# A change to a kernel

A Trainium2 kernel in raw Bass. Each change is traced through the code before it is run; then its result is given, and at the end why.

## The inputs

From the reference program:

~~~python
D_MODEL = 1024
BATCH = 1
SEQ = 256
DEPTH = 2
GRID_W = 64
CTX_LEN = 256
N_MIXERS = 2
HEAD_DIM = 64
DA_HEADS = D_MODEL // (2 * HEAD_DIM)
NA_HEADS = D_MODEL // HEAD_DIM
NA_WIN_ROWS = 8
NA_WIN_COLS = 16
D_FF = ((8 * D_MODEL + 3 * 256 - 1) // (3 * 256)) * 256
ROPE_THETA = 10000.0
Q_BLOCK = 128
EPS = 1e-6
DEPTH_2 = 1
D_CONV = D_MODEL
CONV_WIDTH = 3
MLA_HEADS = 8
QK_NOPE = 128
QK_ROPE = 64
V_HEAD = 128
Q_LORA = 256
KV_LORA = 128
MEM_LEN = 256
MEM_HEADS = 4
MEM_HEAD_DIM = D_MODEL // MEM_HEADS
N_EXPERTS = 16
EXPERT_FF = 1024
CAPACITY_FACTOR = 2
IN_COLS = 3 * D_CONV + Q_LORA + KV_LORA + QK_ROPE + 2 * D_MODEL
_drawn_inputs = setup_inputs
def setup_inputs(seed=0):
    out = dict(first_inputs(seed))
    for name, value in second_inputs(seed + 1).items():
        if name != "x":
            out[name + "_2"] = value
    return out
def setup_inputs(seed=0):
    import zlib
    import numpy as np
    out = dict(_drawn_inputs(seed))
    spreads = {}
    factors = {'norm_mix': 2.88,
     'da_lambda_q1': 4.303,
     'da_lambda_k1': 8.0,
     'da_subln': 3.575,
     'na_rpb': 8.0,
     'norm_mix_g_2': 2.962,
     'conv_b_2': 5.307,
     'q_norm_g_2': 8.0,
     'kv_norm_g_2': 8.0,
     'b_gate_2': 5.979,
     'norm_mem_g_2': 8.0,
     'norm_memkv_g_2': 8.0,
     'norm_moe_g_2': 3.894,
     'norm_final_g_2': 2.828}
    for name, (base, spread) in spreads.items():
        noise = np.random.default_rng([zlib.crc32(name.encode()), seed]).standard_normal(out[name].shape)
        drawn = base * np.exp(spread * noise) if base else spread * noise
        out[name] = __import__('jax').numpy.asarray(drawn.astype(out[name].dtype))
    for name, factor in factors.items():
        out[name] = (out[name] * factor).astype(out[name].dtype)
    return out
~~~

## The kernel

This version passes the check below. Parts that the changes do not touch are left out, as marked.

~~~python
from contextlib import ExitStack
import itertools
import numpy as np
import concourse.bass as bass
from concourse import mybir
F32 = mybir.dt.float32
I32 = mybir.dt.int32
U32 = mybir.dt.uint32
ALU = mybir.AluOpType
ACT = mybir.ActivationFunctionType
AX = mybir.AxisListType
P = 128
D = 1024
KC = D // P
CTX = 256
LAT = 256
# ... lines 17 to 34 left out
UNIT = KC * P
# ... lines 36 to 39 left out
DOUBLE = 2 * UNIT
WIDE = FC // 2 * P
PLAIN, PLAIN_IN = 6, 2
# ... lines 43 to 59 left out
    def __init__(self, name, weights, units, chunks, owner, width=UNIT, share=None, halves=0, plain=0, paired=False,
                 closes=None, skip=None):
        self.name, self.weights, self.units, self.chunks, self.owner, self.width = (
            name, weights, units, chunks, owner, width)
# ... lines 64 to 81 left out
def plan():
# ... lines 83 to 108 left out
    unit = chunk = a = d = k = pairs = 0
    for s in stages:
        s.u0, s.c0, s.a0, s.d0, s.k0 = unit, chunk, a, d, k
# ... lines 112 to 129 left out
        self.eng, self.sem, self.n = eng, sem, 0
# ... lines 131 to 134 left out
def diffusion_moe_kernel(nc, t, out):
    st = plan()
    ctx = ExitStack()
    with ctx:
        def sb(name, shape, dt=F32):
            return ctx.enter_context(nc.sbuf_tensor(name, shape, dt))
        def sem(name):
            return ctx.enter_context(nc.semaphore(name))
        ring_all = sb("ring", [P, SLOTS * WIDE + UNIT])
        ring = ring_all[:, 0:SLOTS * WIDE].rearrange("p (s n) -> p s n", s=SLOTS)
# ... lines 145 to 167 left out
        ps = ctx.enter_context(nc.psum_tensor("ps", [P, 8, 512], F32))
# ... lines 169 to 205 left out
        weight_sums = {
# ... lines 207 to 276 left out
        early = [big[:, j * DOUBLE:(j + 1) * DOUBLE] for j in range(6)]
# ... lines 278 to 333 left out
        s_used = sem("unit_used")
# ... lines 335 to 366 left out
        s_ropeD = sem("rotation_used")
        s_conv = sem("conv_ready")
        s_sel = sem("first_choices")
# ... lines 370 to 375 stand in the diff
        s_pq = sem("products_of_sums")
        s_p1sb = sem("first_product_in_sbuf")
        s_up = sem("up_of_pair")
# ... lines 379 to 410 left out
        s_pair = sem("choice_of_pair")
# ... lines 412 to 442 left out
        for n, (name, src, dst, nk, T, g, inv, m) in enumerate(norms):
# ... lines 444 to 446 left out
            later = name in ("n1l", "n2l")
# ... lines 448 to 509 left out
        def pair_bank(s, m):
            return 3 * ((m + (s.name in ("qk0", "down1"))) % 2)
# ... lines 512 to 523 left out
        def order(s, m):
            return s.m0 + m - s.plain
# ... lines 526 to 536 left out
        def _(sp):
            sp.dma_start(cols[:, :], t["cols"]).then_inc(s_mem, 16)
            sp.dma_start(memT, t["memT"]).then_inc(s_mem, 16)
            def stream(src, u0, off, n, width):
                full = n // SLOTS if n > 3 * SLOTS and u0 >= SLOTS else 0
                def load(i, j):
                    s = (u0 + j) % SLOTS
                    if u0 + j >= SLOTS or not isinstance(i, int):
                        sp.wait_ge(s_used, i * SLOTS + (u0 + j - SLOTS + 1))
# ... lines 546 to 552 left out
            def early_units(a, b):
                for j in range(a, b):
                    sp.dma_start(early[j], experts["down"][4 * (j % 2) + j // 2]).then_inc(s_early, 16)
            for s in st.values():
                if s.name == "memo":
                    sp.wait_ge(s_used, st["mix"].u0 + 8)
# ... lines 559 to 577 left out
            def last_units(i, base, pair):
                for h in range(2):
                    for e in range(2):
                        n = base + 22 + e
                        if h == 0:
                            sp.wait_ge(s_used, i * 24 + (u0 + n - EXPERT_SLOTS + 1))
# ... lines 584 to 587 left out
            def pair_units(i, base, pair, parts, last=False):
                for part, name in enumerate(parts):
                    for j in range(8):
# ... lines 591 to 595 left out
                        if base + n >= EXPERT_SLOTS:
                            sp.wait_ge(s_used, i * 24 + (u0 + base + n - EXPERT_SLOTS + 1))
                        elif at == 0:
                            sp.wait_ge(s_used, st["mla"].u0 + 8)
                        elif at == 1:
                            sp.wait_ge(s_osb, JOBS["mla"][3])
                        elif 2 <= at < 8:
                            sp.wait_ge(s_used, ring_needs[at - 2][0])
                        elif at == 8:
                            sp.wait_ge(s_part, NORM["nmoe"]["n"] + 1)
                        elif at == 9:
# ... lines 607 to 609 left out
                        elif at == EXPERT_SLOTS - 1:
# ... lines 611 to 613 left out
            pair_units(0, -AHEAD, 0, ("gate", "up"))
            with sp.Fori(0, NE // 2 - 2) as i:
                pair_units(i, 16 - AHEAD, 1, ("gate", "up", "down"))
            pair_units(NE // 2 - 2, 16 - AHEAD, 1, ("gate", "up", "down"), last=True)
# ... lines 618 to 625 left out
        def _(pool):
# ... lines 627 to 639 left out
            pool.wait_ge(s_used, st["down0h"].u0)
# ... lines 641 to 648 left out
                        bass.AP(rpb_copies.tensor, (rr - r + 7) * RPB_C + 15,
                                [[table - 1, GRID_W], [RPB_R * RPB_C, HEADS], [1, GRID_W]])).then_inc(s_bias, 16)
            bias0 = COL["b_gate"][0]
# ... lines 652 to 658 stand in the diff
            pool.wait_ge(s_osb, JOBS["mem"][3])
            pool.dma_start(own, t["own"]).then_inc(s_tab, 16)
            pool.wait_ge(s_scat, 1)
            pool.dma_start(grow, bass.AP(t["final2"].tensor, 0, [[0, P], [1, D]])).then_inc(s_grow, 16)
        @block.tensor
        def _(pe):
# ... lines 665 to 673 left out
            def bank_free(s, i, c, per=0):
# ... lines 675 to 678 left out
                elif s.owner == "AD":
                    base, sm = (s.a0, s_freeA) if c % 2 == 0 else (s.d0, s_freeD)
                    pe.wait_ge(sm, i * (per // 2) + (base + c // 2 - 2 + 1))
                elif s.owner == "A":
# ... lines 683 to 687 left out
            def computed(s, c, mm):
                if s.raises(c)[0] == "used":
                    mm.then_inc(s_used, s.share[1])
                else:
                    mm.then_inc(s_chunk, 1)
            def rows(s, rhs, T, nk=KC, per_chunk=1, ready=None, between=None, straight=False):
                kper = nk // per_chunk
                rest = s.units % SLOTS if s.units > 3 * SLOTS and not straight else s.units
                if rest < 4 and between and s.units > rest:
                    rest += SLOTS
                def unit(i, j):
                    c, part = j // per_chunk, j % per_chunk
                    landed(s.u0, i, j)
                    if part == 0:
                        bank_free(s, i, c, SLOTS // per_chunk)
                    for k in range(kper):
                        kk = part * kper + k
                        if ready and j < per_chunk:
                            pe.wait_ge(ready[0], ready[1] + kk)
                        mm = pe.matmul(ps[:, bank(s, c), 0:T], ring[:, slot(s.u0, j), k * P:(k + 1) * P], rhs(kk),
                                       start=kk == 0, stop=kk == nk - 1)
                    mm.then_inc(s_used, 1)
# ... lines 710 to 719 left out
            def seven(s, ready=None, between=None, lead=True):
                T1, T2, T3, T4 = token_sums[s.name]
                def product(m, dst, weights, tokens, first=True, last=True):
                    for k in range(4):
                        mm = pe.matmul(dst, weights[:, k * P:(k + 1) * P], tokens(k), start=first and k == 0,
                                       stop=last and k == 3)
                    return mm
                def parts(m):
                    b = pair_bank(s, m)
                    gate, up = ring[:, slot(s.u0, 2 * m), 0:UNIT], ring[:, slot(s.u0, 2 * m + 1), 0:UNIT]
                    return gate, up, ps[:, b, 0:LAT], ps[:, b + 1, 0:LAT], ps[:, b + 1, LAT:TOK], ps[:, b + 2, 0:LAT], \
                        ps[:, b + 2, LAT:TOK]
                def first(m):
                    gate, up, p1, p6, p7, p4, p5 = parts(m)
                    landed(s.u0, 0, 2 * m)
                    if m >= 2:
                        pe.wait_ge(s_freeA, s.a0 + m - 1)
                    elif s.plain:
                        pe.wait_ge(s_freeD, s.d0)
                    else:
                        pe.wait_ge(s_freeA, s.a0)
                    for k in range(4):
                        if m == 0 and ready:
                            pe.wait_ge(ready[0], ready[1] + k)
                        mm = pe.matmul(p1, gate[:, k * P:(k + 1) * P], xn[:, k, 0:CTX], start=k == 0, stop=False,
                                       skip_group_check=True)
                    mm.then_inc(s_p1, 1)
                def second(m):
                    gate, up, p1, p6, p7, p4, p5 = parts(m)
                    pe.wait_ge(s_p1sb, order(s, m) + 1)
                    for k in range(4, KC):
                        if m == 0 and ready:
                            pe.wait_ge(ready[0], ready[1] + k)
                        mm = pe.matmul(p1, gate[:, k * P:(k + 1) * P], xn[:, k, 0:CTX], start=False, stop=k == KC - 1,
                                       skip_group_check=True)
                    mm.then_inc(s_p2, 1)
                def others(m):
                    gate, up, p1, p6, p7, p4, p5 = parts(m)
                    S1, S2, S4 = weight_sums[s.name][m % 2]
                    landed(s.u0, 0, 2 * m + 1)
                    if m == s.plain:
                        pe.wait_ge(s_tsum, 2 * list(token_sums).index(s.name) + 1)
                    pe.wait_ge(s_wsum, order(s, m) + 1)
# ... lines 763 to 765 left out
                    if m == s.plain:
                        pe.wait_ge(s_tsum, 2 * list(token_sums).index(s.name) + 2)
                    product(m, p7, up[:, 0:512], lambda k: T3[:, k, :]).then_inc(s_pq, 1)
# ... lines 769 to 774 left out
                    mm.then_inc(s_pq, 1)
                def last(m):
                    gate, up, p1, p6, p7, p4, p5 = parts(m)
                    S1, S2, S4 = weight_sums[s.name][m % 2]
                    pe.wait_ge(s_up, order(s, m) + 1)
                    for k in range(4):
                        mm = pe.matmul(p5, S4[:, k * P:(k + 1) * P], xn[:, 4 + k, lat], start=False, stop=k == 3,
                                       skip_group_check=True)
                    mm.then_inc(s_used, 2)
# ... lines 784 to 793 left out
                if s.plain:
                    early, late = slice(0, CTX), lat
# ... lines 796 to 802 left out
                    plain(1, 1, late).then_inc(s_used, 2)
# ... lines 804 to 817 left out
            def seven_narrow(s, tokens, ready, clear, between=None):
                T1, T2, T3, T4 = token_sums[s.name]
                early, later = slice(0, P), slice(P, LAT)
                tsums = 2 * list(token_sums).index(s.name)
                def product(dst, weights, moving, first=True, last=True):
                    for k in range(4):
                        mm = pe.matmul(dst, weights[:, k * P:(k + 1) * P], moving(k), start=first and k == 0,
                                       stop=last and k == 3, skip_group_check=not (first and last))
                    return mm
                def parts(m):
                    b = pair_bank(s, m)
                    gate, up = ring[:, slot(s.u0, 2 * m), 0:UNIT], ring[:, slot(s.u0, 2 * m + 1), 0:UNIT]
                    return gate, up, ps[:, b, 0:P], ps[:, b + 1, 0:P], ps[:, b + 1, P:LAT], ps[:, b + 2, 0:P], \
                        ps[:, b + 2, P:LAT]
                def first(m):
                    gate, up, p1, p6, p7, p4, p5 = parts(m)
                    landed(s.u0, 0, 2 * m)
                    if m >= 2:
                        pe.wait_ge(s_freeA, s.a0 + m - 1)
                    else:
                        pe.wait_ge(s_freeD, clear[m])
                    for k in range(4):
                        if m == 0:
                            pe.wait_ge(ready[0], ready[1] + k)
                        mm = pe.matmul(p1, gate[:, k * P:(k + 1) * P], tokens[:, k, early], start=k == 0, stop=False,
                                       skip_group_check=True)
                    mm.then_inc(s_p1, 1)
                def second(m):
                    gate, up, p1, p6, p7, p4, p5 = parts(m)
                    pe.wait_ge(s_p1sb, order(s, m) + 1)
                    for k in range(4, KC):
                        if m == 0:
                            pe.wait_ge(ready[0], ready[1] + k)
                        mm = pe.matmul(p1, gate[:, k * P:(k + 1) * P], tokens[:, k, early], start=False,
                                       stop=k == KC - 1, skip_group_check=True)
                    mm.then_inc(s_p2, 1)
                def others(m):
                    gate, up, p1, p6, p7, p4, p5 = parts(m)
                    S1, S2, S4 = weight_sums[s.name][m % 2]
                    landed(s.u0, 0, 2 * m + 1)
                    pe.wait_ge(s_wsum, order(s, m) + 1)
                    if m == 0:
                        pe.wait_ge(s_freeD, s.d0)
                        pe.wait_ge(s_tsum, tsums + 1)
                    product(p6, S2, lambda k: T2[:, k // 2, k % 2, :])
                    if m == 0:
                        pe.wait_ge(s_tsum, tsums + 2)
                    product(p7, up[:, 0:512], lambda k: T3[:, k // 2, k % 2, :]).then_inc(s_pq, 1)
                    if m >= 2:
                        pe.wait_ge(*later_done(s, m - 2))
                    product(p4, up[:, 512:UNIT], lambda k: T4[:, k // 2, k % 2, :])
                    product(p5, S1, lambda k: T1[:, k // 2, k % 2, :], first=False, last=False).then_inc(s_pq, 1)
                def last(m):
                    gate, up, p1, p6, p7, p4, p5 = parts(m)
                    S4 = weight_sums[s.name][m % 2][2]
                    pe.wait_ge(s_up, order(s, m) + 1)
                    product(p5, S4, lambda k: tokens[:, 4 + k, later], first=False).then_inc(s_used, 2)
# ... lines 875 to 887 left out
            def seven_down(s, between):
                def tokens_of(half, sl):
                    return lambda k: hid[:, 11 * half + k, sl]
                early, late = slice(0, CTX), lat
                def product(dst, weights, tokens, first=True, last=True):
                    for k in range(11):
                        mm = pe.matmul(dst, weights(k), tokens(k), start=first and k == 0, stop=last and k == 10,
                                       skip_group_check=not (first and last))
                    return mm
                def unit(m, j):
                    return lambda k: ring[:, slot(s.u0, 4 * m + j), k * P:(k + 1) * P]
                def sums(name):
                    return lambda k: down_sum(name, k)
                def first(m):
                    b = pair_bank(s, m)
                    landed(s.u0, 0, 4 * m)
                    if m < 2:
                        pe.wait_ge(s_freeA, s.a0 - 1 + m)
                        pe.wait_ge(s_freeD, s.d0 - 1 + m)
                    else:
                        pe.wait_ge(*later_done(s, m - 2))
                    product(ps[:, b, 0:LAT], unit(m, 0), tokens_of(0, early), last=False).then_inc(s_p1, 1)
                def second(m):
                    b = pair_bank(s, m)
                    landed(s.u0, 0, 4 * m + 1)
                    if m == 0:
                        pe.wait_ge(s_freeD, s.d0)
                    pe.wait_ge(s_p1sb, order(s, m) + 1)
                    product(ps[:, b, 0:LAT], unit(m, 1), tokens_of(1, early), first=False).then_inc(s_p2, 1)
# ... lines 917 to 919 left out
                def others(m):
                    b = pair_bank(s, m)
                    pe.wait_ge(s_wsum, order(s, m) + 1)
                    product(ps[:, b + 1, 0:LAT], sums("S2"), sums("T2"))
                    product(ps[:, b + 1, LAT:TOK], unit(m, 2), sums("T3")).then_inc(s_pq, 1)
                    product(ps[:, b + 2, LAT:TOK], sums("S1"), sums("T1"), first=False, last=False).then_inc(s_pq, 1)
                    if m == 0:
                        second(1)
                    pe.wait_ge(s_up, order(s, m) + 1)
                    product(ps[:, b + 2, LAT:TOK], sums("S4"), tokens_of(1, late), first=False).then_inc(s_used, 4)
# ... lines 930 to 933 left out
                second(0)
                between(1)
                for m in range(3):
                    if m == 0:
                        pe.wait_ge(s_tsum, tsums + 1)
                    fourth(m)
                    if m == 0:
                        pe.wait_ge(s_tsum, tsums + 2)
                    elif m == 1:
                        first(2)
                    else:
                        second(2)
                    others(m)
            def narrow_down(s, before):
                T1, T2, T3, T4 = token_sums[s.name]
                early, later = slice(0, P), slice(P, LAT)
                tsums = 2 * list(token_sums).index(s.name)
                def product(dst, weights, moving, first=True, last=True):
                    for k in range(11):
                        mm = pe.matmul(dst, weights(k), moving(k), start=first and k == 0, stop=last and k == 10,
                                       skip_group_check=not (first and last))
                    return mm
                def tokens_of(half, sl):
                    return lambda k: hid[:, 11 * half + k, sl]
                def unit(m, j):
                    return lambda k: ring[:, slot(s.u0, 4 * m + j), k * P:(k + 1) * P]
                def sums(v):
                    return lambda k: v[:, k, :]
                def first(m):
                    landed(s.u0, 0, 4 * m)
                    if m < 2:
                        pe.wait_ge(s_freeA, before.a1 - 1 + m)
                        pe.wait_ge(s_freeD, before.d1 - 1 + m)
                    else:
                        pe.wait_ge(*later_done(s, m - 2))
                    product(ps[:, pair_bank(s, m), 0:P], unit(m, 0), tokens_of(0, early), last=False).then_inc(s_p1, 1)
                def second(m):
                    landed(s.u0, 0, 4 * m + 1)
                    pe.wait_ge(s_p1sb, order(s, m) + 1)
                    product(ps[:, pair_bank(s, m), 0:P], unit(m, 1), tokens_of(1, early),
                            first=False).then_inc(s_p2, 1)
                def others(m):
                    b = pair_bank(s, m)
# ... lines 977 to 1007 stand in the diff
                    pe.wait_ge(s_mrows, n)
                for c in range(2):
                    for j in range(4):
# ... lines 1011 to 1027 left out
            def tokens(s, lhs, order, after=None, inside=None):
                seen = -1
                for c, (g, q) in enumerate(order):
# ... lines 1031 to 1044 left out
            def norm_sums(name):
# ... lines 1046 to 1048 left out
                for k in range(nk):
                    o = 32 * (k % 4)
                    pe.wait_ge(s_sqL if N["later"] else s_sqA, N["s0"] + k + 1)
# ... lines 1052 to 1084 left out
            def first_heads(s):
# ... lines 1086 to 1106 left out
                for c in range(4):
                    part(c, range(4, KC)).then_inc(s_used, 1)
            def halved(s, rhs, nk, between):
                n = s.halves
                parts = s.units // n
                for j in range(2 * n):
                    c = j % n
                    bank_free(s, 0, j)
                    for part in range(parts):
# ... lines 1116 to 1120 left out
                        if j >= n:
                            mm.then_inc(s_used, 1)
# ... lines 1123 to 1126 left out
            def attention(name):
# ... lines 1128 to 1148 left out
                def values(j):
                    J = jobs[j]
# ... lines 1151 to 1242 left out
            def groups_of_columns(first, last, between=None):
# ... lines 1244 to 1271 left out
                def sums(G):
                    low, high, x, p1, p6, p7, p4, p5 = parts(G)
                    name = groups[G][0]
                    T1, T2, T3, T4 = tile_sums[name]
                    S1, S2, S4 = group_weight_sums[G % 2]
# ... lines 1277 to 1292 left out
                def last_product_of(G):
                    low, high, x, p1, p6, p7, p4, p5 = parts(G)
                    S4 = group_weight_sums[G % 2][2]
                    pe.wait_ge(s_gup, G + 1)
                    for k in range(4):
                        mm = pe.matmul(p5, x(4 + k, 1), S4[:, k], start=False, stop=k == 3, skip_group_check=True)
                        if k == 0:
                            mm.then_inc(s_used, 2)
                        elif k == 2:
                            mm.then_inc(s_used, 2)
# ... lines 1303 to 1329 left out
            pe.wait_ge(s_freeA, st["win"].a1)
            rows(st["winr"], lambda k: x2n[:, k, :], LAT)
            pe.wait_ge(s_freeD, st["win"].d1)
# ... lines 1333 to 1360 left out
            pe.transpose(ps[:, 6, 0:P], ident, ident).then_inc(s_used, 1)
# ... lines 1362 to 1458 left out
            def product(i, base, part, lhs, ahead=False):
                for kk in range(4):
# ... lines 1461 to 1475 left out
                    for a in range(2):
                        k = 2 * kk + a
                        for e in range(2):
# ... lines 1479 to 1482 left out
                            if a and not ahead and base + 8 * part + 2 * kk + e >= 0:
                                mm.then_inc(s_used, 1)
# ... lines 1485 to 1565 left out
        def _(act):
# ... lines 1567 to 1688 left out
            def pair_out(j):
                J = jobs[j]
# ... lines 1691 to 1694 left out
            def turned(j):
                J = jobs[j]
# ... lines 1697 to 1778 left out
            for k in range(6):
                if k == 2:
                    act.wait_ge(*later_done(st["down0"], 0))
                    first_half(st["down0"], 2)
                    act.wait_ge(s_pq, 2 * order(st["down0"], 2) + 1)
# ... lines 1784 to 1808 left out
            for m in range(st["down1"].chunks // 2):
                if m >= 2:
                    act.wait_ge(*later_done(st["down1"], m - 2))
# ... lines 1812 to 1829 left out
            for m in range(s.chunks // 2):
# ... lines 1831 to 1833 left out
                act.wait_ge(s_p2, order(s, m) + 1)
                act.activation(u[:, PLAIN_IN + 2 * m, 0:P], ps[:, pair_bank(s, m), 0:P], ACT.Copy).then_inc(s_freeA, 1)
# ... lines 1836 to 1850 left out
            for g in range(2):
                for later in (1, 0):
                    act.wait_ge(s_zt, 2 * g + 2 - later)
# ... lines 1854 to 1879 left out
            def pair_steps(i, pair, base, last=False):
                act.wait_ge(s_used, i * 24 + (base + 8))
# ... lines 1882 to 1888 left out
                else:
                    act.wait_ge(s_used, i * 24 + (base + 24))
# ... lines 1891 to 1913 left out
        def _(dve):
# ... lines 1915 to 1997 left out
            def mod_products(a, b):
                for n in range(a, b):
                    half, k = n // 8, n % 8
                    sums = mod_sums(half // 2, half % 2)
# ... lines 2002 to 2029 left out
            def gated_half(s, j, l, part):
                chunk_ready(dve, s, 0, j)
                c, later = KC - s.halves + j % s.halves, j // s.halves
# ... lines 2033 to 2051 left out
            def sum_tokens(s, shifted):
                T1, T2, T3, T4 = token_sums[s.name]
                b11, b12, b21, b22 = xn[:, 0:4, 0:CTX], xn[:, 0:4, lat], xn[:, 4:8, 0:CTX], xn[:, 4:8, lat]
# ... lines 2055 to 2058 left out
                dve.tensor_tensor(T4, b21, T2, ALU.subtract).then_inc(s_tsum, 1)
                if s.plain:
                    dve.wait_ge(s_used, s.u0 + 2)
                dve.tensor_tensor(T3, b22, b12, ALU.subtract).then_inc(s_tsum, 1)
            def sum_weights(s, m, beside=None):
                S1, S2, S4 = weight_sums[s.name][m % 2]
                units = []
                for n in (2 * m, 2 * m + 1):
                    dve.wait_ge(s_land[(s.u0 + n) % SLOTS], 16 * ((s.u0 + n) // SLOTS + 1))
                    units.append(ring[:, (s.u0 + n) % SLOTS, 0:UNIT])
                gate, up = units
                if m >= 2:
                    dve.wait_ge(s_used, s.u0 + 2 * (m - 1))
                link(dve.tensor_tensor(S1, up[:, 0:512], up[:, 512:UNIT], ALU.add))
                link(dve.tensor_tensor(S2, S1, gate[:, 0:512], ALU.subtract))
                if beside:
                    beside()
                dve.tensor_tensor(up[:, 0:512], gate[:, 0:512], up[:, 0:512], ALU.subtract)
                dve.tensor_tensor(S4, gate[:, 512:UNIT], S2, ALU.subtract).then_inc(s_wsum, 1)
            def pair_halves(s, m, scale=None):
# ... lines 2079 to 2083 left out
                dve.wait_ge(s_p1sb, order(s, m) + 1)
                dve.wait_ge(s_pq, 2 * (order(s, m)) + 1)
# ... lines 2086 to 2089 left out
                dve.wait_ge(s_pq, 2 * (order(s, m)) + 2)
                return plus, ps[:, b + 2, :], half
            def pair_sums(s, c0, n, mods):
                for m in range(s.chunks // 2):
                    scale = pair_scale(s, m)
                    plus, p, half = pair_halves(s, m, scale if scale < 1 else None)
                    up = qk[:, c0 + 2 * m + 1, :].rearrange("p (a t) -> p a t", a=2)
# ... lines 2097 to 2100 left out
                    dve.wait_ge(s_used, s.u0 + 2 * (m + 1))
# ... lines 2102 to 2104 left out
            def pair_products(s, beside):
# ... lines 2106 to 2108 left out
                for m in range(1, FC):
                    mods = 0 if m in (4, 13) else 1
                    plus, p, half = pair_halves(s, m)
                    up = hid[:, m, :].rearrange("p (a t) -> p a t", a=2)
# ... lines 2113 to 2118 left out
                    dve.wait_ge(s_used, s.u0 + 2 * (m + 1))
# ... lines 2120 to 2123 left out
                    dve.wait_ge(s_up, order(s, m) + 1)
                    dve.tensor_tensor(hid[:, m, :], hid[:, m, :], silu_out[:, m % 2, :], ALU.mult).then_inc(s_freeD, 1)
            def down_products(s):
                b11, b12, b21, b22 = (hid[:, 11 * i:11 * i + 11, sl] for i in (0, 1) for sl in (slice(0, CTX), lat))
                T1, T2, T3, T4 = (down_sums[n][0][1]
                              for n in ("T1", "T2", "T3", "T4"))
                def weights(m):
                    units = []
                    for n in range(4 * m, 4 * m + 4):
                        dve.wait_ge(s_land[(s.u0 + n) % SLOTS], 16 * ((s.u0 + n) // SLOTS + 1))
                        units.append(ring[:, (s.u0 + n) % SLOTS, :].rearrange("p (k c) -> p k c", k=11))
                    a11, a12, a21, a22 = units
# ... lines 2136 to 2140 left out
                    link(parts("S1", lambda k: a21[:, k], lambda k: a22[:, k], ALU.add))
                    S1 = down_sums["S1"][0][1]
                    link(parts("S2", lambda k: S1[:, k], lambda k: a11[:, k], ALU.subtract))
                    dve.tensor_tensor(a21, a11, a21, ALU.subtract)
                    (s4, (k4, s4b)), (s2, (k2, s2b)) = [(v[0][1], v[1]) for v in (down_sums["S4"], down_sums["S2"])]
                    dve.tensor_tensor(s4, a12[:, 0:k4], s2[:, 0:k4], ALU.subtract)
                    dve.tensor_tensor(s4b[:, 0:k2 - k4], a12[:, k4:k2], s2[:, k4:k2], ALU.subtract)
                    dve.tensor_tensor(s4b[:, k2 - k4:11 - k4], a12[:, k2:11], s2b, ALU.subtract).then_inc(s_wsum, 1)
                def gated(c, later, src):
                    return dve.scalar_tensor_tensor(halves[:, later, c, :], src, mod[:, 0, 40 + c, later:later + 1],
                                                    halves[:, later, c, :], ALU.mult, ALU.add)
                dve.wait_ge(s_freeD, s.d0)
                dve.wait_ge(s_used, s.u0)
                link(dve.tensor_tensor(T1, b12, b11, ALU.subtract))
                link(dve.tensor_tensor(T2, b22, T1, ALU.subtract))
                dve.tensor_tensor(T4, b21, T2, ALU.subtract).then_inc(s_tsum, 1)
                dve.wait_ge(s_mred, len(MOD_GROUPS))
                dve.tensor_tensor(T3, b22, b12, ALU.subtract).then_inc(s_tsum, 1)
                weights(0)
                summed = tail[:, 0:TOK]
                for m in range(3):
                    b, half = pair_bank(s, m), second_sum[:, m % 2, :]
                    dve.wait_ge(s_p1sb, order(s, m) + 1)
                    dve.wait_ge(s_pq, 2 * order(s, m) + 1)
                    link(dve.tensor_tensor(half, ps[:, b + 1, 0:LAT], half, ALU.add))
                    link(dve.tensor_tensor(third_sum, ps[:, b + 1, LAT:TOK], half, ALU.add))
                    dve.wait_ge(s_pq, 2 * order(s, m) + 2)
# ... lines 2168 to 2170 left out
                    dve.wait_ge(s_up, order(s, m) + 1)
                    gated(2 * m + 1, 0, summed[:, 0:CTX])
                    gated(2 * m + 1, 1, summed[:, CTX:TOK])
                    dve.wait_ge(s_p2, order(s, m) + 1)
                    gated(2 * m, 0, ps[:, b, 0:LAT])
                    if m == 0:
                        mod_finish(5)
                    dve.wait_ge(s_used, s.u0 + 4 * (m + 1))
                    link(dve.tensor_tensor(half, ps[:, b + 2, LAT:TOK], half, ALU.add))
# ... lines 2180 to 2197 stand in the diff
                                      for sl in (slice(0, P), slice(P, LAT)))
                T1, T2, T3, T4 = token_sums[s.name]
# ... lines 2200 to 2208 stand in the diff
                                                    ALU.mult, ALU.add)
                for m in range(s.chunks // 2):
                    b, (half, third) = pair_bank(s, m), narrow_parts(s, m)
                    dve.wait_ge(s_p1sb, order(s, m) + 1)
# ... lines 2213 to 2218 stand in the diff
                                      third.unsqueeze(1).to_broadcast([P, 2, P]), ALU.add).then_inc(s_up, 1)
                    dve.wait_ge(s_up, order(s, m) + 1)
# ... lines 2221 to 2227 stand in the diff
                    for k in (2 * m, 2 * m + 1):
# ... lines 2229 to 2235 stand in the diff
                                  ALU.mult).then_inc(s_freeD, 1)
            def moved_product(s, m):
                up = moved[2 + m % 2]
                dve.wait_ge(s_silu, m + 1)
                dve.wait_ge(s_freeD, s.d0 + 2 * m + 2)
                dve.scalar_tensor_tensor(hid[:, m, 0:LAT], up[:, 0:LAT], up[:, LAT:LAT + 1], silu_out[:, m % 2, 0:LAT],
                                         ALU.add, ALU.mult).then_inc(s_hid, 1)
            def sum_narrow_tokens(s, X, ready):
                T1, T2, T3, T4 = token_sums[s.name]
                b11, b12, b21, b22 = [X[:, 4 * h:4 * h + 4, q * P:(q + 1) * P].rearrange("p (a b) n -> p a b n", a=2)
                                      for h in range(2) for q in range(2)]
                dve.wait_ge(ready[0], ready[1] + 3)
                link(dve.tensor_tensor(T1, b12, b11, ALU.subtract))
                dve.wait_ge(ready[0], ready[1] + 7)
# ... lines 2250 to 2256 stand in the diff
                link(dve.tensor_tensor(half, ps[:, b + 1, 0:P], half, ALU.add))
                link(dve.tensor_tensor(third, ps[:, b + 1, P:LAT], half, ALU.add))
                dve.wait_ge(s_pq, 2 * order(s, m) + 2)
# ... lines 2260 to 2265 stand in the diff
            def narrow_products(s):
                for m in range(s.chunks // 2):
                    at = hid[:, PLAIN // 2 + m, 0:LAT]
                    narrow_halves(s, m, at)
                    def product():
                        dve.wait_ge(s_gsilu, FC + m)
                        dve.wait_ge(s_up, order(s, m) + 1)
                        dve.tensor_tensor(at, at, silu_out[:, m % 2, 0:LAT], ALU.mult).then_inc(s_freeD, 1)
                    if m + 2 < s.chunks // 2:
                        sum_weights(s, m + 2, product)
# ... lines 2276 to 2282 stand in the diff
                    n = x.shape[1]
                    a, b = ropet[:, 2 * (c % 2), 0:n, :], ropet[:, 2 * (c % 2) + 1, 0:n, :]
                    rot = ps[:, rope_bank(c), 0:n * LAT].rearrange("p (n t) -> p n t", n=n)
# ... lines 2286 to 2296 left out
            def normalise(j):
# ... lines 2298 to 2302 left out
                if J["da"]:
                    sums = J["sums"]
                    link(dve.reciprocal(r[:, 1:2], asum[:, 2 * bf + 1:2 * bf + 2]))
                    link(dve.scalar_tensor_tensor(r[:, 0:1], sums, neg_lam, r[:, 1:2], ALU.mult, ALU.mult))
# ... lines 2307 to 2311 left out
            def outs(j):
                J = jobs[j]
# ... lines 2314 to 2320 left out
            def attention(name, beside=None):
# ... lines 2322 to 2417 left out
            sum_weights(st["k1"], 0)
            sum_weights(st["k1"], 1)
# ... lines 2420 to 2426 left out
            sum_weights(st["gu1"], 0)
# ... lines 2428 to 2441 left out
            moved_product(st["gu1p"], 2)
            sum_weights(st["gu1"], 1)
            narrow_products(st["gu1"])
# ... lines 2445 to 2450 stand in the diff
            newton(var[:, 0:4], rs[:, 0:4], tmp[:, 0:4])
            diagonal(rs[:, 0:4], 4)
            bc = spread_row(4)
# ... lines 2454 to 2459 left out
            def tile_sums_of(name):
                X, T = group_tokens[name], tile_sums[name]
                T1, T2, T3, T4 = T
                b11, b12, b21, b22 = [X[:, 4 * h:4 * h + 4, q * P:(q + 1) * P].rearrange("p (a b) n -> p a b n", a=2)
                                      for h in range(2) for q in range(2)]
                link(dve.tensor_tensor(T1, b12, b11, ALU.subtract))
                link(dve.tensor_tensor(T2, b22, T1, ALU.subtract))
                dve.tensor_tensor(T4, b21, T2, ALU.subtract)
                dve.tensor_tensor(T3, b22, b12, ALU.subtract).then_inc(s_gt, 1)
            def sums_of_group(G, parts=(0, 1, 2, 3)):
                name, g = groups[G]
                S1, S2, S4 = group_weight_sums[G % 2]
# ... lines 2472 to 2479 left out
                if 0 in parts:
                    link(dve.tensor_tensor(S1, high, high2, ALU.add))
                if 1 in parts:
                    link(dve.tensor_tensor(S2, S1, low, ALU.subtract))
                if 2 in parts:
                    dve.tensor_tensor(high, low, high, ALU.subtract)
                if 3 in parts:
                    dve.tensor_tensor(S4, low2, S2, ALU.subtract).then_inc(s_gw, 1)
            def group_rows(G, following=False):
                name, g = groups[G]
                b, half = 3 * (G % 2), second_sum[:, G % 2, :]
                first, second = slice(512 * g, 512 * g + 256), slice(512 * g + 256, 512 * g + 512)
# ... lines 2492 to 2512 left out
                place(0, second, rows2[:, 0, :])
                ins = place(1, second, rows2[:, 1, :])
# ... lines 2515 to 2521 left out
            scaled_rows(st["winq"], 24, 0, 3)
            for k in range(KC):
                dve.tensor_tensor(x2n[:, k, :], x2[:, k, :], bc[:, LAT:2 * LAT], ALU.mult).then_inc(s_normed, 1)
            scaled_rows(st["winp"], 0, 0, 1)
# ... lines 2526 to 2543 stand in the diff
                    scale("nq", spread_row(2))
                elif m == 6:
                    rstd("nkv", 2)
# ... lines 2547 to 2552 stand in the diff
            sums_of_group(1)
            dve.wait_ge(s_brow, 16)
            group_rows(0)
# ... lines 2556 to 2646 left out
            def pair_steps(i, pair, base, last=False):
                dve.wait_ge(s_sg, i + (pair + 1))
                dve.wait_ge(s_used, i * 24 + (base + 16))
# ... lines 2650 to 2655 left out
                dve.tensor_copy(pair_choice.unsqueeze(1), choice[:, bass.ds(i + pair, 1), :]).then_inc(s_pair, 1)
                dve.wait_ge(s_pair, i + (pair + 1))
# ... lines 2658 to 2791 left out
~~~

## The check

Each version is built for the chip and then run in the instruction-level simulator with its race detector on. The run must end, and the outputs must be finite and agree with the reference within bounds. A version can fail by a data race, a semaphore race, a deadlock, NaN or inf, wrong values, a read of memory that it has not written, or a refusal by the build. The simulator fills memory that was never written with NaN and refuses most reads of bytes that still belong to an earlier tile.

## Change 1, to the kernel above

~~~diff
--- before.py
+++ after.py
@@ -370,6 +370,8 @@
         s_rmax = sem("router_max")
         s_rexp = sem("router_exp")
         s_wsum = sem("weight_sums")
+        s_three = sem("three_of_four_wide_weight_sums")
+        s_wide = sem("wide_pair_products_done")
         s_tsum = sem("token_sums")
         s_p1 = sem("first_product")
         s_p2 = sem("second_product_added")
@@ -652,7 +654,7 @@
             pool.dma_start(gate_row, bass.AP(t["cols"].tensor, bias0, [[1, 16], [NCOLS, P], [1, 1]]),
                            allow_slow_non_contiguous=True).then_inc(s_gcopy, 16)
             pool.wait_ge(s_gcopy, 16)
-            pool.wait_ge(s_used, st["winq"].u0)
+            pool.wait_ge(s_wide, st["down1"].chunks // 2)
             pool.dma_start(gate_bias, bass.AP(gate_row.tensor, 0, [[0, P], [1, 16 * P]])).then_inc(s_brow, 16)
             pool.wait_ge(s_ropeD, 8)
             pool.dma_start(cst[:, CONST["cos"][0]:CONST["sin"][1]], t["rope2"]).then_inc(s_tab, 16)
@@ -977,31 +979,37 @@
                     S1, S2, S4 = weight_sums[s.name][m % 2]
                     for j in (2, 3):
                         landed(s.u0, 0, 4 * m + j)
-                    pe.wait_ge(s_wsum, order(s, m) + 1)
+                    pe.wait_ge(s_three, m + 1)
                     if m == 0:
                         pe.wait_ge(s_tsum, tsums + 1)
-                    product(ps[:, b + 1, 0:P], sums(S2), sums(T2))
+                    product(ps[:, b + 1, 0:P], sums(S2), sums(T2)).then_inc(s_used, 1)
+                    if m >= 2:
+                        second(m)
+                    product(ps[:, b + 1, P:LAT], unit(m, 2), sums(T3)).then_inc(s_pq, 1)
                     if m == 0:
                         pe.wait_ge(s_tsum, tsums + 2)
-                    product(ps[:, b + 1, P:LAT], unit(m, 2), sums(T3)).then_inc(s_pq, 1)
-                    product(ps[:, b + 2, 0:P], unit(m, 3), sums(T4))
+                    pe.wait_ge(s_wsum, order(s, m) + 1)
+                    product(ps[:, b + 2, 0:P], unit(m, 3), sums(T4)).then_inc(s_used, 3)
                     product(ps[:, b + 2, P:LAT], sums(S1), sums(T1), first=False, last=False).then_inc(s_pq, 1)
                 def last(m):
                     S4 = weight_sums[s.name][m % 2][2]
                     pe.wait_ge(s_up, order(s, m) + 1)
                     product(ps[:, pair_bank(s, m) + 2, P:LAT], sums(S4), tokens_of(1, later),
-                            first=False).then_inc(s_used, 4)
+                            first=False).then_inc(s_wide, 1)
                 first(0)
                 first(1)
                 second(0)
+                others(0)
                 second(1)
-                for m in range(s.chunks // 2):
-                    if m >= 2:
-                        first(m)
-                    others(m)
-                    if m >= 2:
-                        second(m)
-                    last(m)
+                last(0)
+                others(1)
+                first(2)
+                last(1)
+                others(2)
+                first(3)
+                last(2)
+                others(3)
+                last(3)
             def mod_rows(n):
                 pe.wait_ge(s_mused, 32 * (n + 1))
                 if n:
@@ -2180,18 +2188,28 @@
                     gated(2 * m, 1, half).then_inc(s_freeD, 2)
                     if m < 2:
                         weights(m + 1)
-            def sum_wide_weights(s, m, beside=None):
-                S1, S2, S4 = weight_sums[s.name][m % 2]
+            def wide_units(s, m):
                 units = []
                 for n in range(4 * m, 4 * m + 4):
                     dve.wait_ge(s_land[(s.u0 + n) % SLOTS], 16 * ((s.u0 + n) // SLOTS + 1))
                     units.append(ring[:, (s.u0 + n) % SLOTS, :].rearrange("p (k c) -> p k c", k=11))
-                a11, a12, a21, a22 = units
+                return units
+            def first_wide_sum(s, m):
+                S1 = weight_sums[s.name][m % 2][0]
+                a11, a12, a21, a22 = wide_units(s, m)
                 if m >= 2:
-                    dve.wait_ge(s_used, s.u0 + 4 * (m - 1))
+                    dve.wait_ge(s_wide, m - 1)
                 link(dve.tensor_tensor(S1, a21, a22, ALU.add))
+            def second_wide_sum(s, m):
+                S1, S2, S4 = weight_sums[s.name][m % 2]
+                a11, a12, a21, a22 = wide_units(s, m)
                 link(dve.tensor_tensor(S2, S1, a11, ALU.subtract))
-                dve.tensor_tensor(a21, a11, a21, ALU.subtract)
+            def third_wide_sum(s, m):
+                a11, a12, a21, a22 = wide_units(s, m)
+                dve.tensor_tensor(a21, a11, a21, ALU.subtract).then_inc(s_three, 1)
+            def last_wide_sum(s, m):
+                S1, S2, S4 = weight_sums[s.name][m % 2]
+                a11, a12, a21, a22 = wide_units(s, m)
                 dve.tensor_tensor(S4, a12, S2, ALU.subtract).then_inc(s_wsum, 1)
             def narrow_down_sums(s, before):
                 b11, b12, b21, b22 = (hid[:, 11 * i:11 * i + 11, sl] for i in (0, 1)
@@ -2200,9 +2218,13 @@
                 dve.wait_ge(s_freeD, before.d1)
                 link(dve.tensor_tensor(T1, b12, b11, ALU.subtract))
                 link(dve.tensor_tensor(T2, b22, T1, ALU.subtract))
+                second_wide_sum(s, 0)
+                third_wide_sum(s, 0)
+                dve.tensor_tensor(T3, b22, b12, ALU.subtract).then_inc(s_tsum, 1)
                 dve.tensor_tensor(T4, b21, T2, ALU.subtract).then_inc(s_tsum, 1)
-                dve.tensor_tensor(T3, b22, b12, ALU.subtract).then_inc(s_tsum, 1)
-                sum_wide_weights(s, 1)
+                last_wide_sum(s, 0)
+                first_wide_sum(s, 1)
+                second_wide_sum(s, 1)
                 summed = tail[:, 0:LAT]
                 def gated(c, tokens, src):
                     return dve.scalar_tensor_tensor(h2[:, c, tokens], src, mod[:, 1, 40 + c, 1:2], h2[:, c, tokens],
@@ -2213,6 +2235,8 @@
                     dve.wait_ge(s_pq, 2 * order(s, m) + 1)
                     link(dve.tensor_tensor(half, ps[:, b + 1, 0:P], half, ALU.add))
                     link(dve.tensor_tensor(third, ps[:, b + 1, P:LAT], half, ALU.add))
+                    if m == 0:
+                        third_wide_sum(s, 1)
                     dve.wait_ge(s_pq, 2 * order(s, m) + 2)
                     dve.tensor_tensor(summed.rearrange("p (a t) -> p a t", a=2),
                                       ps[:, b + 2, 0:LAT].rearrange("p (a t) -> p a t", a=2),
@@ -2221,7 +2245,9 @@
                     link(gated(2 * m + 1, slice(0, LAT), summed))
                     dve.wait_ge(s_p2, order(s, m) + 1)
                     gated(2 * m, slice(0, P), ps[:, b, 0:P])
-                    dve.wait_ge(s_used, s.u0 + 4 * (m + 1))
+                    if m == 0:
+                        last_wide_sum(s, 1)
+                    dve.wait_ge(s_wide, m + 1)
                     link(dve.tensor_tensor(half, ps[:, b + 2, P:LAT], half, ALU.add))
                     gated(2 * m, slice(P, LAT), half).then_inc(s_freeD, 2)
                     dve.wait_ge(s_freeD, s.d0 + 2 * m + 2)
@@ -2229,7 +2255,10 @@
                         dve.tensor_scalar(x2[:, k, :], h2[:, k, :], small[:, 128 + k:129 + k], None,
                                           ALU.mult).then_inc(s_nD, 1)
                     if m + 2 < s.chunks // 2:
-                        sum_wide_weights(s, m + 2)
+                        first_wide_sum(s, m + 2)
+                        second_wide_sum(s, m + 2)
+                        third_wide_sum(s, m + 2)
+                        last_wide_sum(s, m + 2)
             def moved_chunk(s, c):
                 chunk_ready(dve, s, 0, c)
                 dve.tensor_tensor(moved[2 * (c % 2) + c // 2 % 2], ps[:, (s.c0 + c) % 4, 0:LAT + 1], row,
@@ -2250,7 +2279,7 @@
                 link(dve.tensor_tensor(T2, b22, T1, ALU.subtract))
                 dve.tensor_tensor(T4, b21, T2, ALU.subtract).then_inc(s_tsum, 1)
                 dve.tensor_tensor(T3, b22, b12, ALU.subtract).then_inc(s_tsum, 1)
-            def narrow_halves(s, m, up, later=None):
+            def narrow_halves(s, m, up, later=None, beside=None):
                 b, (half, third) = pair_bank(s, m), narrow_parts(s, m)
                 dve.wait_ge(s_p1sb, order(s, m) + 1)
                 dve.wait_ge(s_pq, 2 * order(s, m) + 1)
@@ -2260,6 +2289,8 @@
                 dve.tensor_tensor(up.rearrange("p (a t) -> p a t", a=2),
                                   ps[:, b + 2, 0:LAT].rearrange("p (a t) -> p a t", a=2),
                                   third.unsqueeze(1).to_broadcast([P, 2, P]), ALU.add).then_inc(s_up, 1)
+                if beside:
+                    beside(m)
                 dve.wait_ge(s_used, s.u0 + 2 * (m + 1))
                 dve.tensor_tensor(half if later is None else later, ps[:, b + 2, P:LAT], half,
                                   ALU.add).then_inc(s_late if later is None else s_freeD, 1)
@@ -2276,7 +2307,7 @@
                     else:
                         product()
                     if m + 2 == s.chunks // 2:
-                        sum_wide_weights(st["down1"], 0)
+                        first_wide_sum(st["down1"], 0)
             def rope(first, xs, cos, sin):
                 for c, x in enumerate(xs, first):
                     dve.wait_ge(s_rope, c + 1)
@@ -2445,6 +2476,7 @@
             link(dve.tensor_tensor(small[:, 128:136], col("final", 0, 8), col("mix2", 0, 8), ALU.mult))
             narrow_down_sums(st["down1"], st["gu1"])
             sum_weights(st["win"], 0)
+            sum_weights(st["win"], 1)
             dve.wait_ge(s_stat, NORM["nfm"]["n"] + 1)
             link(dve.tensor_scalar(var[:, 0:2], ps[:, 4, 0:2], EPS, None, ALU.add))
             link(dve.scalar_tensor_tensor(var[:, 2:4], var[:, 0:2], EPS, ps[:, 4, 2:4], ALU.mult, ALU.add))
@@ -2526,18 +2558,13 @@
             sum_narrow_tokens(st["win"], x2n, (s_normed, 1))
             scaled_rows(st["winp"], 0, 1, 2)
             s = st["win"]
-            sum_weights(s, 1)
-            for m in range(s.chunks // 2):
-                c = PLAIN_IN + 2 * m
-                narrow_halves(s, m, u[:, c + 1, :], u[:, c, P:LAT])
+            def small_steps(m):
                 if m < 2:
                     for k in range(4 * m, 4 * m + 4):
                         ins = dve.scalar_tensor_tensor(h2[:, k, :], h2[:, k, :], col("final", k), bc[:, 0:LAT],
                                                        ALU.mult, ALU.mult)
                     link(ins)
-                if m + 2 < s.chunks // 2:
-                    sum_weights(s, m + 2)
-                if m == 2:
+                elif m == 2:
                     rstd("nq", 2)
                     diagonal(rs[:, 0:2], 2)
                 elif m == 4:
@@ -2547,6 +2574,11 @@
                     diagonal(rs[:, 0:2], 2)
                 elif m == 8:
                     scale("nkv", spread_row(2))
+            for m in range(s.chunks // 2):
+                c = PLAIN_IN + 2 * m
+                narrow_halves(s, m, u[:, c + 1, :], u[:, c, P:LAT], small_steps)
+                if m + 2 < s.chunks // 2:
+                    sum_weights(s, m + 2)
             sums_of_group(0)
             chunk_ready(dve, st["winr"], 0, 0)
             dve.tensor_copy(u[:, 43, :], ps[:, st["winr"].c0 % 4, 0:LAT]).then_inc(s_freeD, 1)
~~~

### Trace

**Step 1. Hunks in order.**
- Two semaphores, `s_three` and `s_wide`, are added.
- The pool wait before the `gate_bias` DMA moves from `s_used >= winq.u0` to `s_wide >= 4`.
- PE `narrow_down`: `others` waits `s_three` first and `s_wsum` only before p4. `s_used` rises by 1 after p6 and by 3 after p4. `last` raises `s_wide`. The calls are reordered.
- DVE: `sum_wide_weights` becomes the helper `wide_units` and four sum functions.
- `narrow_down_sums`: T3 is made before T4, and the weight sums are spread out.
- `narrow_halves` gains `beside`.
- `narrow_products` makes only S1 of down1, m=0.
- `sum_weights(win, 1)` moves up to just after `sum_weights(win, 0)`.
- The win loop passes `small_steps` as `beside`.

**Step 2. DVE sums for m=0.** Is S1 intact when S2 is formed? `first_wide_sum(down1, 0)` ends in `link`, and `second_wide_sum(s, 0)` follows on DVE with another `link`. `third_wide_sum` overwrites a21 in place. Its earlier reader was S1, already linked. `s_three`=1 therefore means S1, S2 and the new a21 are all done. S4 reads a12 and S2, then raises `s_wsum`. The operand shapes and memories are those of the removed function.

**Step 3. Tokens at m=0.** T1 and T2 are linked, T3 raises `s_tsum` to tsums+1 and T4 to tsums+2. PE waits +1 before p6 (S2, T2) and p7 (a21, T3). It waits +2 before p4 (T4) and p5 (S1, T1). The swap on DVE matches the swap on PE.

**Step 4. When is each ring unit released?** With +1 after p6(m), unit 4m counts as free. Its readers are `first(m)`, earlier on PE, and the S2 and a21 ops, both covered by `s_three >= m+1`. With +3 after p4(m), units 4m+1 to 4m+3 are free. a12 is read by `second(m)` and by the S4 op:
- `second(0)` precedes `others(0)`.
- `second(1)` precedes `others(1)`.
- For m=2 and 3, `second(m)` sits between p6 and p7.
- S4 is covered by the `s_wsum` wait before p4.

a21 is read by p7, which is before p4, and a22 by p4 itself. Matmuls complete in program order, as the Trainium skill's TensorE page says, so the increments are sound. The total stays 4 per m.

`last_wide_sum` calls `wide_units`, which waits again on the landing of unit 4m, whose slot may already be reloading. The threshold was already met and observed by DVE, and a later load only raises the value. The function does not read a11.

**Step 5. S buffers.** S4 is read by `last(m)`, after `s_used` has risen. Does anything overwrite it early? `first_wide_sum(m+2)` waits `s_wide >= m+1`, which is `last(m)`. m=2 waits 1 and m=3 waits 2. The half-sum read on DVE waits `s_wide >= m+1`, so `last(m)` has finished in bank b+2. The pool wait of 4 is `last(3)`. The printed old threshold on `s_used` would have fired before it, and it was replaced.

**Step 6. Progress through down1.** PE runs first0, first1, second0, others0, second1, last0, others1, first2, last1, others2, first3, last2, others3, last3.
- others0 needs `s_three` 1, `s_wsum` for 0 and both `s_tsum` values. All are issued before DVE waits on any product of m=0. The landing wait for units 4 to 7 comes after them.
- DVE at m=0 waits first `s_pq` (p7), makes a21 of m=1 (`s_three`=2), waits second `s_pq`, raises `s_up`, waits `s_p2`, makes S4 of m=1, then waits `s_wide` 1. last0 needs `s_up` and `second(1)`, and the latter needs the landing of unit 5 and ACT's copy of first1. No cycle.
- others1 needs `s_three` 2 and its `s_wsum`, both issued before that `s_wide` wait.
- first2 needs `later_done(0)`, whose body is left out; by use it is the DVE `s_freeD` raise, which follows last0.
- others2 needs `s_three` 3, from the end of DVE m=0. Units 8 to 11 need early `s_used` counts, and others0 has given u0+4.
- first3 needs DVE m=1 done, which needs `s_wide` 2. last1 is earlier on PE.
- last2 needs `s_up` of m=2, given after others2. others3 needs `s_three` 4, from the end of DVE m=1. last3 closes likewise.

**Step 7. PSUM.** down1 m=0 and m=2 use banks 3 to 5, m=1 and m=3 banks 0 to 2. In others2, `second(2)` continues bank 3 between p6 and p7 of bank 4. It has no start flag, and no start has hit bank 3 since first2. p7's start clears bank 4 bits after p6 is complete. In bank 5, p4 starts, p5 writes with clear bits, and `last` adds, with no other start between. DVE reads bank 4 only after p7, and bank 5 after p5. PE re-enters bank 5 only after `s_up`. ACT has copied bank 3 before `second`, by `s_p1sb`. No conflict appears.

**Step 8. `sum_weights(win, 1)` moved up.** It waits for units win.u0+2 and +3, before DVE handles the nfm statistics. Could it starve? `scaled_rows` names three winq and two winp chunks, so win.u0+3 is about winq.u0+8. The old code already needed units 4 to 7 of down1 landed before any release, so SLOTS is at least 8. The load then needs about `s_used >= winq.u0+1`, one winq unit. That product needs x2, written in the down1 loop, and a free bank, not the reciprocal root. It appears to progress. The buffers `weight_sums["win"][1]` are in left-out lines. Down1's readers are finished by `s_wide` 4, but an overlap with x2 or another live buffer cannot be excluded. The `s_wsum` order, win 0 then win 1, is kept.

**Step 9. `small_steps` inside `narrow_halves`.** It runs after `s_up` and before the `s_used` wait. last(m) needs only `s_up`, so it is not held. At m=2 `rstd("nq")` now precedes the later half of m=2 and `sum_weights(4)`. Must PE pass others(4) before giving that statistic? In the old code the statistic already had to arrive before DVE iteration 3, hence before last(3) could run. The exact PE placement (lines 875 to 887) is left out. The same reasoning covers m=4, 6 and 8. `half` must survive the small steps. Those printed write h2, `rs` and a diagonal, but the helper bodies are left out. At m=0 and 1, h2 is scaled by `bc[:, 0:LAT]`, formed earlier.

**Step 10. Weighing.** No printed line gives a fault. The riskiest new access is last(m) reading S4 after `s_used` has already counted its units. It is closed by `dve.wait_ge(s_wide, m - 1)` and the pool's `s_wide` wait. The residual risk is hidden aliasing of win's second sums, or the hidden PE placement of the statistics. The forecast is a pass.

Verdict before the run: it passes the check (chance of passing: 79 in 100).

### Result

The version passed the check. It also gave the right result on a Trainium2 chip.

## Why change 1 passed

A near version failed with a data race:

~~~text
RaceCondition: Single-core race (core 0)
WRITE(ring) without proper synchronization with prior op READ(ring) which is DVE instruction #1239, but this WRITE is only synchronized with DVE instructions through #1237. The current op is SDMA packets on HWDGE queue of SP (qSPDynamicHW) engines 0,1,2,3,4,5,6,7,8,9,10,11,12,13,14,15 (#199 on engine 0).
Prior Instruction I-11443 : DVE TensorTensor wait:S[unit_landed_3]>=384 out=[dt.float32@aux_set:[[12288, 128], [1, 1408]]] in=[dt.float32@ring_set+1408:[[12288, 128], [1, 1408]], dt.float32@work_set+1408:[[5120, 128], [1, 1408]]] op=AluOpType.subtract  update:S[weight_sums]++1
[cut]
~~~

From that version to this one (the hunks that bear on the fault; 4 others are left out):

~~~diff
--- before.py
+++ after.py
@@ -973,5 +973,6 @@
                     landed(s.u0, 0, 4 * m + 1)
                     pe.wait_ge(s_p1sb, order(s, m) + 1)
-                    return product(ps[:, pair_bank(s, m), 0:P], unit(m, 1), tokens_of(1, early), first=False)
+                    product(ps[:, pair_bank(s, m), 0:P], unit(m, 1), tokens_of(1, early),
+                            first=False).then_inc(s_p2, 1)
                 def others(m):
                     b = pair_bank(s, m)
@@ -982,26 +983,23 @@
                     if m == 0:
                         pe.wait_ge(s_tsum, tsums + 1)
-                    mm = product(ps[:, b + 1, 0:P], sums(S2), sums(T2))
-                    if m == 2:
-                        mm = second(m)
-                    mm.then_inc(s_used, 2 if m < 3 else 1)
+                    product(ps[:, b + 1, 0:P], sums(S2), sums(T2)).then_inc(s_used, 1)
+                    if m >= 2:
+                        second(m)
                     product(ps[:, b + 1, P:LAT], unit(m, 2), sums(T3)).then_inc(s_pq, 1)
                     if m == 0:
                         pe.wait_ge(s_tsum, tsums + 2)
-                    mm = product(ps[:, b + 2, 0:P], unit(m, 3), sums(T4))
-                    if m < 3:
-                        mm.then_inc(s_used, 2)
+                    pe.wait_ge(s_wsum, order(s, m) + 1)
+                    product(ps[:, b + 2, 0:P], unit(m, 3), sums(T4)).then_inc(s_used, 3)
                     product(ps[:, b + 2, P:LAT], sums(S1), sums(T1), first=False, last=False).then_inc(s_pq, 1)
                 def last(m):
                     S4 = weight_sums[s.name][m % 2][2]
-                    pe.wait_ge(s_wsum, order(s, m) + 1)
                     pe.wait_ge(s_up, order(s, m) + 1)
                     product(ps[:, pair_bank(s, m) + 2, P:LAT], sums(S4), tokens_of(1, later),
-                            first=False).then_inc(s_pair, 1)
+                            first=False).then_inc(s_wide, 1)
                 first(0)
                 first(1)
-                second(0).then_inc(s_p2, 1)
+                second(0)
                 others(0)
-                second(1).then_inc(s_p2, 1)
+                second(1)
                 last(0)
                 others(1)
@@ -1012,5 +1010,4 @@
                 last(2)
                 others(3)
-                second(3).then_inc(s_used, 3)
                 last(3)
             def mod_rows(n):
~~~

The easiest place to break is the early release of ring units. Unit `4m+1` (a12) is read by PE in `second(m)` and by DVE in `last_wide_sum`, so a PE matmul may release it only once both are done. The version raises `s_used` by just 1 after p6. It then runs `pe.wait_ge(s_wsum, order(s, m) + 1)` before the p4 product that ends in `.then_inc(s_used, 3)`. `s_wsum` is raised by the S4 subtraction itself.

The near version gave `2 if m < 3 else 1` after p6 and waited for `s_wsum` only in `last(m)`. The message names a DVE subtract that reads `ring_set+1408`, writes `aux_set` and updates `weight_sums`. That is a12 minus S2, unordered with the SP load into the same slot.

The pair is likely m=0. There DVE issues a21, T3, T4, S4. Waiting `tsums + 1` covers T3, two instructions before S4, as #1237 is before #1239. For m=2 or 3, S4 directly follows a21, and `s_three` would cover all but S4.

The rule is in the message: a ring write must be ordered after the earlier read. The DMA page likewise puts semaphore waits on the issuing sequencer, here the `s_used` wait before the load.

The near version's `last` also raises `s_pair`, a name that the printed kernel binds to `choice_of_pair`; the message says nothing about the effect of that.

The trace in hindsight. The forecast was right. Step 4 decided it: a12's two readers are covered by `second(m)` and by the `s_wsum` wait before the +3. The recount agrees: 1 + 3 = 4 units per m. The message's row stride of 12288 equals 8 × 1408 + 1024, so there are 8 slots, consistent with step 8's lower bound.

Step 9 is incomplete: arrival of the statistic before `last(3)` shows that PE gives it before `others(4)`, which now waits on a later `sum_weights`, only if `last(3)` precedes `others(4)` on PE. That order lies in left-out lines, and only the result settles it for this build. Step 8's aliasing doubt and its "about winq.u0+8", and step 6's reading of `later_done`, also rested on left-out lines. The pass settles that no stall or reported race arises from them.

To carry over. When a buffer's release moves to an earlier matmul, list every reader on every engine and check that each is either PE work no later than the releasing matmul or covered by a wait before the reload. In the near version a DVE subtraction could still be reading the unit after the PE work that released it.
